# A change to a kernel

A Trainium2 kernel in Tile. Each change is traced through the code before it is run; then its result is given, and at the end why.

## The inputs

From the reference program:

~~~python
D_MODEL = 1024
BATCH = 1
SEQ = 256
DEPTH = 2
GRID_W = 64
CTX_LEN = 256
N_MIXERS = 2
NA_HEADS = 16
NA_HEAD_DIM = D_MODEL // NA_HEADS
NA_WIN_R = 8
NA_WIN_C = 16
NA_QCOLS = 16
NA_KCOLS = NA_QCOLS + NA_WIN_C
DIFF_HEADS = 8
DIFF_HEAD_DIM = 64
DIFF_V_DIM = 2 * DIFF_HEAD_DIM
Q_BLOCK = 128
ROPE_THETA = 10000.0
ROPE_AXIS_DIM = DIFF_HEAD_DIM // 2
D_FF = 2816
N_EXPERTS = 8
TOP_K = 2
D_FF_EXPERT = 3584
NORM_EPS = 1e-6
kernel_name = "hybrid_natten_diffattn_moe_dit"
_drawn_inputs = setup_inputs
def setup_inputs(seed: int = 0) -> dict:
    key = jax.random.key(seed)
    ks = iter(jax.random.split(key, 40))
    D = D_MODEL
    def nrm(shape, scale):
        return jax.random.normal(next(ks), shape, jnp.float32) * scale
    def gain(n):
        return 1.0 + nrm((n,), 0.01)
    inp = {}
    inp["x"] = nrm((BATCH, SEQ, D), 1.0)
    inp["c"] = nrm((BATCH, D), 1.0)
    inp["ctx"] = nrm((BATCH, CTX_LEN, D), 1.0)
    inp["c_ctx"] = nrm((D,), 1.0)
    inp["l0_w_ada"] = nrm((D, 6 * D), 0.5 * D ** -0.5)
    inp["l0_b_ada"] = nrm((6 * D,), 0.02)
    inp["l0_norm_mix"] = gain(D)
    inp["l0_w_qkv"] = nrm((D, 3 * D), D ** -0.5)
    inp["l0_rpb"] = nrm((NA_HEADS, 2 * NA_WIN_R - 1, 2 * NA_WIN_C - 1), 0.1)
    inp["l0_w_o"] = nrm((D, D), D ** -0.5)
    inp["l0_norm_ffn"] = gain(D)
    inp["l0_w_gate"] = nrm((D, D_FF), D ** -0.5)
    inp["l0_w_up"] = nrm((D, D_FF), D ** -0.5)
    inp["l0_w_down"] = nrm((D_FF, D), D_FF ** -0.5)
    inp["l1_w_ada"] = nrm((D, 6 * D), 0.5 * D ** -0.5)
    inp["l1_b_ada"] = nrm((6 * D,), 0.02)
    inp["l1_norm_mix"] = gain(D)
    inp["l1_w_qkv"] = nrm((D, 3 * D), D ** -0.5)
    inp["l1_lambda_q1"] = nrm((DIFF_HEAD_DIM,), 0.1)
    inp["l1_lambda_k1"] = nrm((DIFF_HEAD_DIM,), 0.1)
    inp["l1_lambda_q2"] = nrm((DIFF_HEAD_DIM,), 0.1)
    inp["l1_lambda_k2"] = nrm((DIFF_HEAD_DIM,), 0.1)
    inp["l1_subln"] = gain(DIFF_V_DIM)
    inp["l1_w_o"] = nrm((D, D), D ** -0.5)
    inp["l1_norm_ffn"] = gain(D)
    inp["l1_w_router"] = nrm((D, N_EXPERTS), D ** -0.5)
    inp["l1_w_gate"] = nrm((N_EXPERTS, D, D_FF_EXPERT), D ** -0.5)
    inp["l1_w_up"] = nrm((N_EXPERTS, D, D_FF_EXPERT), D ** -0.5)
    inp["l1_w_down"] = nrm((N_EXPERTS, D_FF_EXPERT, D), D_FF_EXPERT ** -0.5)
    inp["final_norm"] = gain(D)
    return inp
def setup_inputs(seed=0):
    import zlib
    import numpy as np
    out = dict(_drawn_inputs(seed))
    spreads = {}
    factors = {'l0_norm_mix': 8.0,
     'l0_rpb': 8.0,
     'l0_norm_ffn': 8.0,
     'l1_norm_mix': 8.0,
     'l1_lambda_q2': 5.729,
     'l1_lambda_k2': 3.778,
     'l1_subln': 64.0,
     'l1_norm_ffn': 8.0,
     'final_norm': 33.892,
     'l1_lambda_q1': 6.784,
     'l1_lambda_k1': 5.22}
    for name, (base, spread) in spreads.items():
        noise = np.random.default_rng([zlib.crc32(name.encode()), seed]).standard_normal(out[name].shape)
        drawn = base * np.exp(spread * noise) if base else spread * noise
        out[name] = __import__('jax').numpy.asarray(drawn.astype(out[name].dtype))
    for name, factor in factors.items():
        out[name] = (out[name] * factor).astype(out[name].dtype)
    return out
~~~

## The kernel

This version passes the check below. Parts that the changes do not touch are left out, as marked.

~~~python
import math
from contextlib import ExitStack
from itertools import islice
import numpy as np
import concourse.bass as bass
import concourse.tile as tile
from concourse import mybir
F32 = mybir.dt.float32
F32R = mybir.dt.float32r
I32 = mybir.dt.int32
U32 = mybir.dt.uint32
AF = mybir.ActivationFunctionType
OP = mybir.AluOpType
AX = mybir.AxisListType
D = 1024
S = 256
C = 256
T = S + C
KC = D // 128
GRID_W = 64
WIN_R, WIN_C = 8, 16
NH0 = 16
NH1 = 8
FF = 2816
NFF = FF // 128
HALF = NFF // 2
# ... lines 27 to 33 stand in the diff
ADN = (0, 1, 2, 3, 4, 5, 7)
DPULL = 3
AGU = (1,)
LAM_INIT = 0.8 - 0.6 * math.exp(-0.3 * 1)
NEG = -1.0e30
def _cols(v):
    return np.ascontiguousarray(np.asarray(v).reshape(-1, 128).T)
def _consts():
    f = np.float32
    ident = np.eye(128, dtype=f)
    upper = np.triu(np.ones((128, 128), f), 1)
    iota = np.broadcast_to(np.arange(128, dtype=f), (128, 128))
    iota8 = np.broadcast_to(np.arange(8, dtype=f), (128, 8))
    return np.concatenate([ident, upper, iota, iota8], axis=1)
def _rope():
    f = np.float32
    pos = np.arange(S)
    inv = (f(10000.0) ** (-np.arange(0, 32, 2, dtype=f) / f(32))).astype(f)
    cs, sn = np.zeros((128, S), f), np.zeros((128, S), f)
    for p in range(128):
        d = p % 64
        x = (pos // GRID_W if d < 32 else pos % GRID_W).astype(f)
        a = (x * inv[d % 16]).astype(f)
        cs[p] = np.cos(a)
        sn[p] = np.sin(a) * (-1.0 if d % 32 < 16 else 1.0)
    return np.concatenate([cs, sn], axis=1)
CO = {"ident": (0, 128), "upper": (128, 256), "iota": (256, 384), "iota8": (384, 392)}
def _bias_index():
    q = np.arange(S)
    r, c = q // GRID_W, q % GRID_W
    dr = r[None, :] - r[:, None] + WIN_R - 1
    ws = np.clip(c - WIN_C // 2, 0, GRID_W - WIN_C)
    ok = (c[None, :] >= ws[:, None]) & (c[None, :] < ws[:, None] + WIN_C)
    dc = np.where(ok, c[None, :] - c[:, None] + WIN_C - 1, 2 * WIN_C - 1)
    return dr, dc
def prep(inp):
    g = {k: np.asarray(v) for k, v in inp.items()}
    a = {}
    xt = np.concatenate([g["x"][0], g["ctx"][0]], axis=0).T
    a["xT"] = np.ascontiguousarray(xt.reshape(KC, 128, 2, S).transpose(1, 2, 0, 3))
    a["consts"] = _consts()
    a["rope"] = _rope()
    cond = np.stack([g["c"][0], g["c_ctx"]], axis=-1)
    parts = [cond.reshape(KC, 128, 2).transpose(1, 0, 2).reshape(128, 16)]
    parts += [_cols(g["l0_b_ada"]), _cols(g["l1_b_ada"])]
    parts += [_cols(g[n]) for n in ("l0_norm_mix", "l0_norm_ffn", "l1_norm_mix", "l1_norm_ffn")]
    parts += [g["l1_subln"].reshape(128, 1)]
    parts += [g["l1_w_router"].reshape(KC, 128, NE).transpose(1, 0, 2).reshape(128, KC * NE)]
    lam = np.concatenate([g["l1_lambda_q1"], g["l1_lambda_k1"], g["l1_lambda_q2"], g["l1_lambda_k2"]])
    a["lam"] = lam.reshape(1, 256)
    a["small"] = np.concatenate(parts, axis=1)
    a["rows"] = np.stack([g["final_norm"], g["l1_b_ada"][5 * D:]], axis=0)
    rpb = np.pad(g["l0_rpb"], ((0, 0), (0, 0), (0, 1)), constant_values=NEG)
    dr, dc = _bias_index()
    b = rpb[:, dr, dc]
    a["bias"] = np.ascontiguousarray(b.reshape(NH0, 2, 128, S))
    for i in (0, 1):
        w = g[f"l{i}_w_ada"].reshape(KC, 128, 3, UNIT)
        if i == 0:
            w0 = w[:, :, 0].reshape(2, 4, 128, 2, 4, 256)
            a["ada00"] = np.ascontiguousarray(w0.transpose(4, 0, 2, 1, 3, 5).reshape(4, 2, 128, UNIT))
        w = w.reshape(4, 2, 128, 3, 2, 1024)
        a[f"ada{i}"] = np.ascontiguousarray(w.transpose(3, 4, 0, 2, 1, 5).reshape(3, 8, 128, UNIT)[1 - i:])
        w = g[f"l{i}_w_qkv"].reshape(KC, 128, 3, 4, 2, 128)
        qk = w[:, :, :2].transpose(3, 4, 1, 2, 0, 5).reshape(4, 2, 128, UNIT)
        v = w[:, :, 2].transpose(2, 1, 0, 3, 4).reshape(4, 1, 128, UNIT)
        a[f"qkv{i}"] = np.ascontiguousarray(np.concatenate([qk, v], axis=1))
        w = g[f"l{i}_w_o"].reshape(2, 4, 128, 2, 4, 128)
        a[f"wo{i}"] = np.ascontiguousarray(w.transpose(0, 3, 2, 4, 1, 5).reshape(2, 2, 128, UNIT))
# ... lines 103 to 107 left out
    w = gu[..., :3072].reshape(2, NE, 4, 2, 128, 3, 4, 256)
    a["egu"] = np.ascontiguousarray(w.transpose(1, 5, 2, 4, 3, 6, 0, 7).reshape(NE, 12, 128, 2 * UNIT))
    w = gu[..., 3072:].reshape(2, NE, 2, 4, 128, 4, 128)
    a["eboth"] = np.ascontiguousarray(w.transpose(1, 2, 4, 3, 5, 0, 6).reshape(NE, 2, 128, 2 * UNIT))
    w = g["l1_w_down"].reshape(NE, 7, 4, 128, D)
    a["edown"] = np.ascontiguousarray(w.transpose(0, 1, 3, 2, 4).reshape(NE, 7, 128, 2 * UNIT))
# ... lines 114 to 122 left out
        self.on, self.work = False, []
# ... lines 124 to 136 left out
class Stream:
# ... lines 138 to 145 left out
    def order(self, units):
        self.units = units
        self.index = {u[0]: i for i, u in enumerate(units)}
    def ring(self, name, *pools):
        self.rings[name] = [p for p in pools for _ in range(p[1])]
# ... lines 151 to 154 left out
    def pair(self, name):
        ring = self.rings[name]
        i = self.count[name] % len(ring)
        if ring[i] is None:
# ... lines 159 to 172 left out
    def load_to(self, n):
        while self.loaded < min(n, len(self.units)):
            key, ap, cols, _, name = self.units[self.loaded]
            if callable(ap):
                ap = ap()
            if name not in self.rings or ap is None:
                return
            if cols > UNIT:
                t = self.pair(name)
                if t is None:
# ... lines 183 to 192 left out
    def piece(self, n):
        while self.split < min(n, len(self.units)):
# ... lines 195 to 204 left out
            c = slice(o, min(o + PIECE, cols))
            n_ = c.stop - o
# ... lines 207 to 210 left out
            self.nc.scalar.copy(h[:, :n_], r[:, c])
            later(lambda: self.nc.vector.tensor_sub(l[:, :n_], r[:, c], h[:, :n_].bitcast(F32)))
# ... lines 213 to 231 left out
    def unit(self, key, ahead=None):
        i = self.index[key]
        self.split_to(i + 1 + (self.ahead if ahead is None else ahead))
# ... lines 235 to 240 left out
def body(tc, A, out):
    nc = tc.nc
    V, SC, PE, GP = nc.vector, nc.scalar, nc.tensor, nc.gpsimd
# ... lines 244 to 303 left out
    steps = [(e, j) for e in range(NE) for j in range(4)]
# ... lines 305 to 320 left out
    units += expert_units(ORDER[0])
    def mm3(o, sH, sL, mH, mL, start, stop):
        PE.matmul(o, sH, mH, start=start, stop=False)
        PE.matmul(o, sH, mL, start=False, stop=False)
        PE.matmul(o, sL, mH, start=False, stop=stop)
    with ExitStack() as top:
        cp = top.enter_context(tc.tile_pool(name="consts", bufs=1))
# ... lines 328 to 338 left out
        ident = cst("ident")
        ones = cp.tile([128, 128], F32, name="ones")
        GP.memset(ones, 1.0)
        sil = cp.tile([128, KC, 32], F32, name="sil")
        GP.memset(sil, 0.0)
# ... lines 344 to 349 left out
        def ada_out(l, s, lo, n, src):
# ... lines 351 to 354 left out
            if s != 1 and lo <= c < lo + n:
                gn = sm(("nm" if s == 0 else "nf") + str(l))
                for v in range(2):
                    V.scalar_tensor_tensor(scal[:, l, s // 2, v], mod[:, l, s, v, c:c + 8], 1.0, gn,
                                           op0=OP.add, op1=OP.mult)
        def ada_acc(l, s, k, acc):
            w = st.raw_unit(("ada", l, s, k))
            for i in range(2):
                wk = w[:, 1024 * i:1024 * i + 1024]
                for v in range(2):
                    x = sil[:, 2 * (k % 4) + i, v:v + 1]
                    if k % 4 == 0 and i == 0:
                        V.tensor_scalar(acc[v], wk, x, None, op0=OP.mult)
                    else:
                        V.scalar_tensor_tensor(acc[v], wk, x, acc[v], op0=OP.mult, op1=OP.add)
                yield
        def ada_mm(l, s, h, psp, tag):
            p = psp.tile(None, None, tag)
            for k in range(KC):
                w = st.raw_unit(("ada", l, s, 4 * h + k // 2))
                for j in range(4):
                    PE.matmul(p[32 * j:32 * j + 32, :256], sil[:, k, :],
                              w[:, 1024 * (k % 2) + 256 * j:1024 * (k % 2) + 256 * j + 256],
                              start=(k == 0), stop=(k == KC - 1), tile_position=(0, 32 * j),
# ... lines 379 to 381 left out
            SC.copy(adas[:, :256], p[:, :256])
            yield
            p = psp.tile(None, None, tag)
            for q in range(2):
                PE.transpose(p[:, 128 * q:128 * q + 128], adas[:, 128 * q:128 * q + 128], ident)
# ... lines 387 to 389 left out
        def ada_sum(acc, psp, tag):
            p = psp.tile(None, None, tag)
            for v in range(2):
                for j in range(4):
                    PE.matmul(p[32 * j:32 * j + 32, 256 * v:256 * v + 256], ones[:, :32],
                              acc[v][:, 256 * j:256 * j + 256], start=True, stop=True,
                              tile_position=(0, 32 * j), skip_group_check=True)
            SC.copy(adas, p)
        def ada_end(l, s, h, psp, tag):
            p = psp.tile(None, None, tag)
            for q in range(4):
                PE.transpose(p[:, 128 * q:128 * q + 128], adas[:, 128 * q:128 * q + 128], ident)
# ... lines 402 to 404 left out
            if (l, s, h) == (1, 2, 1):
                for j in range(0, 4, 2):
                    p = psp.tile(None, None, tag)
                    for i in range(2):
                        PE.matmul(p[:, 256 * i:256 * i + 256],
                                  ident[:, 32 * (j + i):32 * (j + i) + 1].to_broadcast([128, 128]), adas[:, :256],
                                  start=True, stop=True)
                    c = slice(256 * j, 256 * j + 512)
                    V.tensor_add(g2r[:, c], p, g2r[:, c])
# ... lines 414 to 423 left out
        def ada00(c, psp):
            p = psp.tile(None, None, "o")
            for h in range(2):
                w = st.raw_unit(("ada00", c, h))
                for k4 in range(4):
                    k = 4 * h + k4
                    for j in range(4):
                        PE.matmul(p[32 * j:32 * j + 32, :128], sil[:, k, :],
                                  w[:, 512 * k4 + 128 * j:512 * k4 + 128 * j + 128],
                                  start=(k == 0), stop=(k == KC - 1), tile_position=(0, 32 * j),
                                  skip_group_check=True)
            t = misc.tile([128, 128], F32, name="adas0", bufs=1)
            SC.copy(t, p[:, :128])
            p = psp.tile(None, None, "pt")
            PE.transpose(p[:, :128], t, ident)
            src = p[:, :128].rearrange("r (t c x) -> r x t c", t=2, c=2, x=32)
            b = sm("b0")[:, 0:16].rearrange("r (t c) -> r t c", t=2)[:, :, 2 * c:2 * c + 2]
            cc = slice(2 * c, 2 * c + 2)
            for v in range(2):
                V.tensor_add(mod[:, 0, 0, v].rearrange("r (t c) -> r t c", t=2)[:, :, cc], src[:, v], b)
                V.scalar_tensor_tensor(scal[:, 0, 0, v, cc], mod[:, 0, 0, v, 8 + 2 * c:10 + 2 * c], 1.0,
                                       sm("nm0")[:, cc], op0=OP.add, op1=OP.mult)
# ... lines 446 to 449 left out
        def rstd(ss, n, dim, eps=None):
# ... lines 451 to 453 left out
            if eps is None:
                V.tensor_scalar(v, ss, 1.0 / dim, EPS, op0=OP.mult, op1=OP.add)
            elif isinstance(eps, list):
                for i in range(n):
                    V.scalar_tensor_tensor(v[:, i:i + 1], ss[:, i:i + 1], 1.0 / dim, eps[i],
                                           op0=OP.mult, op1=OP.add)
            else:
                V.scalar_tensor_tensor(v, ss, 1.0 / dim, eps, op0=OP.mult, op1=OP.add)
            V.tensor_scalar(y, v.bitcast(I32), -0.5, float(0x5F3759DF), op0=OP.mult, op1=OP.add)
            V.tensor_scalar(v, v, -0.5, None, op0=OP.mult)
            yf = y.bitcast(F32)
            for _ in range(3):
                for i in range(n):
                    V.scalar_tensor_tensor(t[:, i:i + 1], yf[:, i:i + 1], v[:, i:i + 1], yf[:, i:i + 1],
                                           op0=OP.mult, op1=OP.mult)
                V.scalar_tensor_tensor(yf, t, 1.5, yf, op0=OP.add, op1=OP.mult)
            return yf
        def row_bcast(r, n, p):
            for i in range(n):
                dg = misc.tile([128, 128], F32, name="dg", bufs=3)
                V.tensor_scalar(dg, ident, r[:, i:i + 1], None, op0=OP.mult)
                last = PE.matmul(p[:, 128 * i:128 * i + 128], ones, dg, start=True, stop=True)
            return last
        def warm(n, tag, after=None):
            with tc.issue_after(after.ins) if after else ExitStack():
                p = PT.tile(None, None, tag)
                for _ in range(n):
                    PE.matmul(p[:, :128], ones, ones, start=True, stop=True)
        class Norm:
# ... lines 483 to 486 left out
            def add(self, res, last):
                q = self.ss if self.first else self.sbp.tile([128, S], F32, name="sq", bufs=4)
                SC.activation(q, res, AF.Square)
                if not self.first:
                    (V if last else GP).tensor_add(self.ss, self.ss, q)
                self.first = False
            def sums(self, p, o):
                for i in range(2):
                    PE.matmul(p[:, o + i:o + i + 1], self.ss[:, 128 * i:128 * i + 128], ones[:, 0:1],
# ... lines 496 to 503 left out
            def chunk(self, l, n, k, res, h32=None, split=True):
# ... lines 505 to 507 left out
                V.scalar_tensor_tensor(t, res, scal[:, l, n, v, k:k + 1], self.rb, op0=OP.mult, op1=OP.mult)
                if h32 is not None:
                    SC.activation(h32, t, AF.Identity, bias=b, scale=1.0)
                if split:
                    c = slice(S * v, S * v + S)
                    SC.activation(hH[:, k, c], t, AF.Identity, bias=b, scale=1.0)
# ... lines 514 to 516 left out
        psp = mid.enter_context(tc.tile_pool(name="ps", bufs=1, space=bass.MemoryType.PSUM))
        class PT:
            bufs = {"mm": 3, "s": 2, "pt": 2, "o": 1}
# ... lines 520 to 522 left out
        lp = top.enter_context(tc.tile_pool(name="late", bufs=1, side="right"))
        resL = lp.tile([128, KC, S], F32, name="resL")
        g2r = lp.tile([128, D], F32, name="g2r")
# ... lines 526 to 537 left out
        with tc.tile_pool(name="x0", bufs=1) as xp:
# ... lines 539 to 545 left out
            with tc.manual_schedule(engines={mybir.EngineType.Activation}):
# ... lines 547 to 560 left out
                def first_mm(c, k):
                    for t in range(2):
                        if (c, t) not in ps1:
                            ps1[c, t] = PT.tile(None, None, "pt" if c and t else "mm")
# ... lines 565 to 581 left out
        def residual(l, n, c, p, v):
            V.scalar_tensor_tensor(rr[v][:, c], p[:, :S], gate(l, n, v)[:, c:c + 1], rr[v][:, c],
                                   op0=OP.mult, op1=OP.add)
        def wo_gen(l, oH, oL, nv):
            for n in range(KC):
                w = st.unit(("wo", l, 0, n // 4), 1 - l)
                p = PT.tile(None, None, "mm")
# ... lines 589 to 595 left out
        def wo_rest(l, oH, oL, v, after):
            nm = Norm(sc_p, v)
            tk = slice(S * v, S * v + S)
            for n in range(KC):
                w = st.unit(("wo", l, 1, n // 4))
                p = PT.tile(None, None, "mm")
# ... lines 602 to 612 left out
        at = ap_.enter_context(tc.tile_pool(name="att", bufs=1))
# ... lines 614 to 616 left out
        def evac_q(i, p, n, scale):
            rows = slice(0, 64), slice(64, 128)
            for b in range(2):
                SC.activation(QH[i][rows[b], b, :n], p[rows[b], :n], AF.Copy, scale=scale)
            for b in range(2):
                SC.activation(QH[i][rows[1 - b], b, :n], p[rows[b], :n], AF.Copy, scale=scale)
            H, L = QH[i], QL[i]
            def low():
                for b in range(2):
                    V.scalar_tensor_tensor(L[rows[b], b, :n], p[rows[b], :n], scale, H[rows[b], b, :n].bitcast(F32),
                                           op0=OP.mult, op1=OP.subtract)
# ... lines 628 to 631 left out
        def evac_k(p, kk, n0, n1):
            rows = slice(0, 64), slice(64, 128)
            for b in range(2):
                SC.copy(kk[rows[b], b, n0:n1], p[rows[b], n0:n1])
            def low():
                for b in range(2):
                    V.tensor_sub(kk[rows[1 - b], b, n0:n1], p[rows[b], n0:n1], kk[rows[b], b, n0:n1].bitcast(F32))
            later(low)
        def evac_v(l, g, half, p):
            tb = slice(2 * half, 2 * half + 2)
# ... lines 642 to 647 left out
            SC.copy(H, src)
# ... lines 649 to 655 left out
        def alloc_qk(pair, nq):
            QH[pair] = at.tile([128, 2, nq], F32R, name=f"QH{nq}", bufs=2)
            QL[pair] = at.tile([128, 2, nq], F32R, name=f"QL{nq}", bufs=2)
            for b in range(2):
                GP.memset(QL[pair][64 * (1 - b):64 * (1 - b) + 64, b].bitcast(F32), 0.0)
            KK[pair] = at.tile([128, 2, T], F32R, name="KK", bufs=2)
        def v_gen(l, g):
            w = st.unit(("qkv", l, g, 2), None if l else 0 if g else 1)
            alloc_v(l, g)
            for half in range(2):
                p = PT.tile(None, None, "mm")
                for i in range(2):
                    tb = 2 * half + i
                    o = p[:, 256 * i:256 * i + 256]
                    for k in range(KC):
                        tk = slice(128 * tb, 128 * tb + 128)
# ... lines 672 to 678 left out
        def qkv0_gen(g):
            yield from v_gen(0, g)
            for c in range(2):
# ... lines 682 to 684 left out
                for t in range(2):
                    w = unit_c(u, t)
                    p = PT.tile(None, None, "mm")
# ... lines 688 to 702 left out
        for _ in v_gen(0, 0):
# ... lines 704 to 715 left out
        def score0(i, qb):
            pair, b = divmod(i, 2)
            p = PT.tile(None, None, "s")
            scores(p, pair, b, slice(128 * qb, 128 * qb + 128), slice(0, T))
# ... lines 720 to 722 left out
            V.tensor_scalar(m[:, 1:2], m[:, 0:1], -1.0, None, op0=OP.mult)
            SC.activation(s, s, AF.Exp, bias=m[:, 1:2], scale=1.0, accum_out=m[:, 2:3])
            soft[i, qb] = (s, m)
        def score0c(i):
            pair, b = divmod(i, 2)
            p = PT.tile(None, None, "s")
            for qb in range(2):
                tk = slice(256 + 128 * qb, 384 + 128 * qb)
                scores(p[:, 256 * qb:256 * qb + 256], pair, b, tk, slice(S, T))
# ... lines 732 to 734 left out
            V.tensor_scalar(mc[:, 2:4], mc[:, 0:2], -1.0, None, op0=OP.mult)
            for qb in range(2):
                SC.activation(ec[:, qb], p[:, 256 * qb:256 * qb + 256], AF.Exp, bias=mc[:, 2 + qb:3 + qb],
                              scale=1.0, accum_out=mc[:, 4 + qb:5 + qb])
            soft[i, 2] = (ec, mc)
        def norm0(i, part):
            if not part:
                for qb in range(2):
                    s, m = soft[i, qb]
                    V.reciprocal(m[:, 3:4], m[:, 2:3])
                    V.tensor_scalar(s, s, m[:, 3:4], None, op0=OP.mult)
# ... lines 746 to 748 left out
            for qb in range(2):
                SC.activation(ec[:, qb], ec[:, qb], AF.Copy, scale=mc[:, 6 + qb:7 + qb])
        ptl = {}
        def turn0(i, hf):
# ... lines 753 to 756 left out
            for kc in range(2):
                for qb in range(2):
                    src = soft[i, 2][0][:, qb] if hf == 2 else soft[i, qb][0][:, 256 * hf:256 * hf + 256]
                    PE.transpose(p[:, kc, 128 * qb:128 * qb + 128], src[:, 128 * kc:128 * kc + 128], ident)
            SC.copy(H, p)
# ... lines 762 to 764 left out
        def value0(i, hf):
# ... lines 766 to 780 left out
            r = slice(64 * b, 64 * b + 64)
            SC.copy(o[r], p[64 * (1 - b):64 * (1 - b) + 64])
            def split():
                SC.copy(oH[r, pair], o[r])
# ... lines 785 to 789 left out
        def pull(gen, n):
            for _ in range(n):
# ... lines 792 to 797 left out
        nc.gpsimd.dma_start(lv[:, :S], A["lam"].to_broadcast([128, 256]))
        for i in range(2):
            V.tensor_tensor_reduce(lv[:, 256:320], lv[:, 128 * i:128 * i + 64], lv[:, 128 * i + 64:128 * i + 128],
                                   1.0, 0.0, OP.mult, OP.add, lamt[:, i:i + 1])
# ... lines 802 to 804 left out
        V.tensor_scalar(lamt[:, 5:6], sm("subln"), 1.0 - LAM_INIT, None, op0=OP.mult)
        load_bias(0)
        adq = chain(*[ada_mm(0, s, h, PT, "mm") for s, h in ((1, 0), (1, 1), (2, 0))])
# ... lines 808 to 834 left out
        with tc.manual_schedule(engines={mybir.EngineType.Activation}):
# ... lines 836 to 844 left out
            for i in range(NH0 + 1):
                done = 0
                for n, _ in enumerate(head0(i)):
                    to = PACE[i] * (n + 1) // 9
                    for _ in range(done, to):
# ... lines 850 to 852 left out
            for _ in range(100):
                step()
            for _ in adq:
# ... lines 856 to 872 left out
        nc.gpsimd.dma_start(g2r, A["rows"][1:2].to_broadcast([128, D]))
        aH, aL = {}, {}
        def glu(f, pg, pu):
# ... lines 876 to 881 left out
            SC.copy(aH[f], a)
# ... lines 883 to 886 left out
        for hf in range(2):
            f0 = 0
            if hf == 0:
                ps = [PT.tile(None, None, "mm" if i < 3 else "pt") for i in range(4)]
                us = [st.unit(("gu", f), 1 - f) for f in range(2)]
                for v in range(2):
                    tk = slice(S * v, S * v + S)
                    for f in range(2):
                        for t in range(2):
                            w = unit_c(us[f], t)
                            for k in range(KC):
                                mm3(ps[2 * f + t][:, tk], *w(k), hH[:, k, tk], hL[:, k, tk],
                                    k == 0, k == KC - 1)
                for f in range(2):
                    glu(f, ps[2 * f], ps[2 * f + 1])
                f0 = 2
            for f in range(f0, HALF):
                u = st.unit(("gu", hf * HALF + f))
                pp = []
                for t in range(2):
                    w = unit_c(u, t)
                    p = PT.tile(None, None, "mm")
# ... lines 909 to 914 left out
            if hf == 0:
                while (0, 2, 1) not in ada_done:
                    next(gen1)
                for c in range(KC):
                    w = st.unit(("dn", 0, 0, c))
                    p = PT.tile(None, None, "mm")
# ... lines 921 to 925 left out
            else:
                pull(gen1, 100)
                gen = iter(())
                for v in range(2):
                    nm = Norm(sc_p, v)
                    tk = slice(S * v, S * v + S)
                    for c in range(KC):
                        w = st.unit(("dn", 1, v, c))
                        p = PT.tile(None, None, "mm")
# ... lines 935 to 951 left out
        at = ap_.enter_context(tc.tile_pool(name="att1", bufs=1))
# ... lines 953 to 956 left out
        def rope(p):
# ... lines 958 to 960 left out
            SC.copy(t1, p[:, :S])
            V.stream_shuffle(sw, t1, shuf)
            V.tensor_mul(t2, p[:, :S], trig[:, :S])
            GP.tensor_mul(sw, sw, trig[:, S:])
            GP.tensor_add(t2, t2, sw)
# ... lines 966 to 973 left out
        def qkv1_gen(g):
            for c in range(2):
# ... lines 976 to 978 left out
                for t in range(2):
                    w = unit_c(u, t)
                    p = PT.tile(None, None, "mm")
# ... lines 982 to 988 left out
        def first_qkv1():
            us = st.unit(("qkv", 1, 0, 0)), st.unit(("qkv", 1, 0, 1), 0)
            tiles = [(c, t) for c in range(2) for t in range(2)]
            ps = {ct: PT.tile(None, None, "mm" if i < 3 else "pt") for i, ct in enumerate(tiles)}
            for v in range(2):
                tk = slice(S * v, S * v + S)
                for c, t in tiles:
                    if t >= v:
                        for k in range(KC):
                            mm3(ps[c, t][:, tk], *unit_c(us[c], t)(k), hH[:, k, tk], hL[:, k, tk],
                                k == 0, k == KC - 1)
            for c in range(2):
                alloc_qk(c, S)
                for t in range(2):
                    qk1(c, ps[c, t], t)
            for _ in v_gen(1, 0):
# ... lines 1005 to 1008 left out
        def stage_a1(i):
            a = {}
            for qb in range(2):
                tk = slice(128 * qb, 128 * qb + 128)
                es, m = [], at.tile([128, 8], F32, name="m8", bufs=4)
                for b in range(2):
                    p = PT.tile(None, None, "s")
                    scores(p, i, b, tk, slice(0, T))
                    V.tensor_reduce(m[:, b:b + 1], p, axis=AX.X, op=OP.max)
                    V.tensor_scalar(m[:, 2 + b:3 + b], m[:, b:b + 1], -0.125, None, op0=OP.mult)
                    e = at.tile([128, T], F32, name="sx1", bufs=5)
                    SC.activation(e, p, AF.Exp, bias=m[:, 2 + b:3 + b], scale=0.125,
# ... lines 1021 to 1024 left out
        def stage_b1(i):
# ... lines 1026 to 1028 left out
            for qb in range(2):
                (e0, e1), m = a[qb]
                V.reciprocal(m[:, 6:7], m[:, 5:6])
                V.scalar_tensor_tensor(m[:, 7:8], m[:, 6:7], lamt[:, 4:5], m[:, 4:5], op0=OP.mult, op1=OP.mult)
                V.scalar_tensor_tensor(e0, e1, m[:, 7:8], e0, op0=OP.mult, op1=OP.add)
                V.scalar_tensor_tensor(m[:, 0:1], m[:, 4:5], EPS, m[:, 4:5], op0=OP.mult, op1=OP.mult)
            for hf in range(2):
                p = PT.tile(None, None, "pt").rearrange("p (k q) -> p k q", k=2)
                for kc in range(2):
                    for qb in range(2):
                        kk = 2 * hf + kc
                        PE.transpose(p[:, kc, 128 * qb:128 * qb + 128],
                                     a[qb][0][0][:, 128 * kk:128 * kk + 128], ident)
                SC.copy(H[:, 2 * hf:2 * hf + 2], p)
# ... lines 1043 to 1047 left out
        def stage_c1(i):
# ... lines 1049 to 1051 left out
            vc = slice(128 * c, 128 * c + 128)
# ... lines 1053 to 1057 left out
            SC.activation(o, p[:, :S], AF.Copy, scale=lamt[:, 5:6])
            ohd[i] = (o, q)
        def stage_d1(i, *fill):
            o, q = ohd.pop(i)
            p = PT.tile(None, None, "o")
            for tb in range(2):
                last = PE.matmul(p[:, 256 + tb:257 + tb], q[:, 128 * tb:128 * tb + 128], ones[:, 0:1],
# ... lines 1065 to 1072 left out
            SC.copy(oH[:, i, :S], o)
            V.tensor_sub(oL[:, i, :S], o, oH[:, i, :S].bitcast(F32))
        wra = op_.tile([128, KC, NE], F32, name="wra")
        rcst = op_.tile([128, NE], F32, name="rcst")
        wr = sm("router").rearrange("p (k e) -> p k e", k=KC)
        V.tensor_mul(wra, wr, scal[:, 1, 1, 0].unsqueeze(2).to_broadcast([128, KC, NE]))
        p = PT.tile(None, None, "o")
        for k in range(KC):
            PE.matmul(p[:, :NE], shift(1, 1, 0)[:, k:k + 1].to_broadcast([128, 128]), wr[:, k],
                      start=(k == 0), stop=(k == KC - 1))
        V.tensor_copy(rcst, p[:, :NE])
# ... lines 1084 to 1107 left out
        def wo_part(n, k0, k1):
            if n not in pw:
                pw[n] = PT.tile(None, None, "s" if n in (3, 4) else "mm")
# ... lines 1111 to 1132 left out
        def turn(n):
# ... lines 1134 to 1136 left out
            for tb in range(2):
                r = resL[:, n, 128 * tb:128 * tb + 128]
                PE.transpose(by_token[tb][:, 128 * c:128 * c + 128], r, ident)
            last = PE.matmul(pr[:NE, :S], wra[:, n], resL[:, n], start=(n == 0), stop=(n == KC - 1))
# ... lines 1141 to 1160 left out
        SC.copy(cum[:, 0], cst("upper"))
        SC.copy(cum[:, 1], ones)
        lg, mx, ix, o1, o2, gt, mk, rk = (rt[:, :, 8 * i:8 * i + 8] for i in range(8))
        lgT = adas[:NE, :S]
        SC.copy(lgT, pr[:NE, :S])
        pr = PT.tile(None, None, "s")
        for tb in range(2):
            PE.transpose(pr[:, 8 * tb:8 * tb + 8], lgT[:, 128 * tb:128 * tb + 128], ident[:NE, :NE])
        warm(24, "mm", last)
# ... lines 1170 to 1172 left out
        for tb in range(2):
            V.scalar_tensor_tensor(lg[:, tb], pr[:, 8 * tb:8 * tb + 8], rn[:, tb:tb + 1], rcst, op0=OP.mult, op1=OP.add)
        for tb in range(2):
# ... lines 1176 to 1179 left out
        for tb in range(2):
# ... lines 1181 to 1187 left out
        hT = resL.rearrange("p k s -> p (k s)").rearrange("p (b d) -> p b d", b=2)
        for tb in range(2):
            SC.activation(hT[:, tb, :512], y[:, tb, :512], AF.Copy, scale=rn[:, tb:tb + 1])
        for tb in range(2):
            SC.activation(hT[:, tb, 512:], by_token[tb], AF.Copy, scale=rn[:, tb:tb + 1])
        for tb in range(2):
            SC.copy(y[:, tb, 512:], by_token[tb])
        V.tensor_copy(mk, mkr.bitcast(F32))
        V.tensor_copy(rk, pk[:, 0:16].rearrange("p (b e) -> p b e", b=2))
        ep = top.enter_context(tc.tile_pool(name="exp", bufs=1, side="right"))
# ... lines 1198 to 1200 left out
        dis, scat, xg = {}, {}, {}
        blocks, order = list(BLOCKS[0]), list(ORDER[0])
        banks = {n: [PT.tile(None, None, n) for _ in range(c)] for n, c in PT.bufs.items()}
        used = dict.fromkeys(banks, 0)
        aTs, xgs = ([ep.tile(shape, F32, name=f"{n}{i}") for i in range(2)]
                    for n, shape in (("aT", [128, 2, 3, 128]), ("xg", [128, KC, 96])))
        scats = [ep.tile([128, S], F32R, name=f"scat{i}") for i in range(2)]
        oe = [low[:, 1536:], ep.tile([128, 512], F32, name="oe")]
        def bank(n):
            used[n] += 1
            return banks[n][(used[n] - 1) % len(banks[n])]
        def slots_of(e):
            return 32 * blocks[e]
# ... lines 1214 to 1218 left out
        def slots(e, d, n):
            p = bank("o")
            for tb in range(2):
                PE.transpose(p[:n, 128 * tb:128 * tb + 128], d[:, tb], ident)
            scat[e] = scats[turn_of[e] % 2]
            SC.copy(scat[e][:n], p[:n, :256])
        def gather_half(hf, d, u, tag, n):
            p = bank(tag)
            for c in range(4):
                k = 4 * hf + c
                for tb in range(2):
                    PE.matmul(p[:, n * c:n * c + n], hT[:, tb, 128 * k:128 * k + 128], d[:, tb],
                              start=(tb == 0), stop=(tb == 1))
            for c in range(4):
                k = 4 * hf + c
                a, b, pc = scal[:, 1, 1, 0, k:k + 1], shift(1, 1, 0)[:, k:k + 1], p[:, n * c:n * c + n]
                if hf:
                    SC.activation(u[:, k, :n], pc, AF.Identity, bias=b, scale=a)
                else:
                    V.tensor_scalar(u[:, k, :n], pc, a, b, op0=OP.mult, op1=OP.add)
        def gather(e):
            xg[e] = xgs[turn_of[e] % 2]
            for hf in range(2):
                gather_half(hf, dis[e], xg[e], ("o", "pt")[hf], slots_of(e))
        def natural(pd, tiles):
            for g in range(4):
                r = slice(32 * g, 32 * g + 32)
                c = slice(256 * g, 256 * g + 256)
                for b, p in enumerate(pd):
                    V.tensor_mul(tiles[g // 2][32 * b:32 * b + 32, 256 * (g % 2):256 * (g % 2) + 256], p[r], g2r[r, c])
                if g % 2:
                    yield
        def collect(e, pd):
            n = slots_of(e)
            for hf, _ in enumerate(natural(pd, oe)):
                c = slice(512 * hf, 512 * hf + 512)
                SC.copy(eH[:n, c], oe[hf][:n])
                V.tensor_sub(eL[:n, c], oe[hf][:n], eH[:n, c].bitcast(F32))
        def add_rows(e, p, tb, c):
            V.scalar_tensor_tensor(y[:, tb, c], p, gts[:, tb, e:e + 1], y[:, tb, c], op0=OP.mult, op1=OP.add)
        def scatter(e, hf):
            c = slice(512 * hf, 512 * hf + 512)
            n = slots_of(e)
            for tb in range(2):
                p = bank(("o", "pt")[tb])
                s = scat[e][:n, 128 * tb:128 * tb + 128]
                PE.matmul(p, s, eH[:n, c], start=True, stop=False)
                PE.matmul(p, s, eL[:n, c], start=False, stop=True)
                add_rows(e, p, tb, c)
        turn_of = {e: t for t, e in enumerate(order)}
        rk1 = mp.tile([128, 2, 8], F32, name="rk1")
        rks = mp.tile([128, 2, 8], F32, name="rks")
        V.scalar_tensor_tensor(rk1, rk, 1.0, mk, op0=OP.add, op1=OP.mult)
        V.tensor_scalar(rks, rk1, -1.0, None, op0=OP.add)
        dis[0] = dispatch(0, rks, slots_of(0))
# ... lines 1274 to 1279 left out
        def first_gates():
            slots(0, dis[0], slots_of(0))
            pk = bank("o")
            for tb in range(2):
                PE.matmul(pk[:, :8], ones, mk[:, tb], start=(tb == 0), stop=(tb == 1))
# ... lines 1285 to 1287 left out
            V.scalar_tensor_tensor(key[:, 0], cnt, 8.0, i8, op0=OP.mult, op1=OP.subtract)
# ... lines 1289 to 1292 left out
            V.tensor_scalar(key[:, 2], key[:, 2], 0.0, float(NE - 1), op0=OP.max, op1=OP.min)
            V.tensor_copy(ordi, key[:, 2])
            expert.extend(nc.values_load(ordi[0:1, r:r + 1], engines=[mybir.EngineType.SP], min_val=0,
                                         max_val=NE - 1) for r in range(1, NE))
            pm = mp.tile([128, 8, 8], F32, name="pm")
            px = mp.tile([128, 8, 8], F32, name="px")
            V.tensor_tensor(pm, i8.unsqueeze(1).to_broadcast([128, 8, 8]),
                            key[:, 2].unsqueeze(2).to_broadcast([128, 8, 8]), op=OP.is_equal)
            def placed(o, x):
                V.tensor_tensor(px, pm, x.unsqueeze(1).to_broadcast([128, 8, 8]), op=OP.mult)
# ... lines 1303 to 1312 left out
            for tb in range(2):
                V.tensor_scalar(gt[:, tb], o1[:, tb], gs[:, tb, 3:4], None, op0=OP.mult)
                V.scalar_tensor_tensor(gt[:, tb], o2[:, tb], gs[:, tb, 4:5], gt[:, tb], op0=OP.mult, op1=OP.add)
                placed(gts[:, tb], gt[:, tb])
            placed(key[:, 3], cnt)
            V.memset(caps[:, 0:6], 96.0)
            V.memset(caps[:, 6:8], 64.0)
            V.tensor_scalar(key[:, 4, 0:1], key[:, 3, 4:5], 64.0, -32.0, op0=OP.is_le, op1=OP.mult)
            V.tensor_scalar(caps[:, 4:6], caps[:, 4:6], key[:, 4, 0:1], None, op0=OP.add)
            V.tensor_sub(key[:, 4], key[:, 3], caps)
            V.tensor_scalar(key[:, 4], key[:, 4], 0.0, None, op0=OP.max)
            V.tensor_reduce(key[:, 0, 0:1], key[:, 4], axis=AX.X, op=OP.max)
            V.tensor_copy(cnti[:, 1:2], key[:, 0, 0:1])
            V.scalar_tensor_tensor(key[:, 0, 0:1], key[:, 3, 4:5], -64.0, key[:, 0, 0:1], op0=OP.add, op1=OP.max)
            V.tensor_copy(cnti[:, 0:1], key[:, 0, 0:1])
        act = {}
        pds = {}
        turned = {}
        def quarters(out, w, lhs, rhs, c0, start):
            for g in range(4):
                PE.matmul(out[32 * g:32 * g + 32, :w], lhs(g), rhs[:, c0 + w * g:c0 + w * g + w],
                          start=start, stop=False, tile_position=(0, 32 * g), skip_group_check=True)
        def gate_up(e, j, hf, ps):
            if j < 3:
                keys, w = [("egu", e, 4 * j + 2 * hf + u) for u in range(2)], 512
            else:
                keys, w = [("eboth", e, hf)], 256
            parts = [(key, i, c0) for key in keys for i in range(2) for c0 in range(0, UNIT, 4 * w)]
            for x, (key, i, c0) in enumerate(parts):
                k = 4 * hf + x
                r = st.raw_unit(key)[i]
                for b in range(blocks[e]):
                    quarters(ps[b], w, lambda g: xg[e][:, k, 32 * b:32 * b + 32], r, c0, k == 0)
        def transposes(i):
            e, j = at(i)
            nb, w = blocks[e], 256 if j < 3 else 128
            s = act.pop(i)
            t = turned[i] = aTs[i % 2]
            for q in range(w // 128):
                p = bank("pt")
                for b in range(nb):
                    PE.transpose(p[:, 128 * b:128 * b + 128], s[:, b * w + 128 * q:b * w + 128 * q + 128], ident)
                (SC.copy if q else V.tensor_copy)(t[:, q, :nb], p[:, :128 * nb].rearrange("p (b s) -> p b s", b=nb))
        def down(i):
            e, j = at(i)
            nb = blocks[e]
            t = turned.pop(i)
            if j == 0:
                pa = bank("s")
                pds[e] = [pa[:, :256], pa[:, 256:512]]
                if nb > 2:
                    pds[e].append(bank("s")[:, :256])
            p = pds[e]
            for u in range(2 if j < 3 else 1):
                r = st.raw_unit(("edown", e, 2 * j + u))
                for f in range(4):
                    g, q = divmod(4 * u + f, 2 if j < 3 else 1)
                    for b in range(nb):
                        quarters(p[b], 256, lambda _: t[:, q, b, 32 * g:32 * g + 32], r[f // 2], D * (f % 2),
                                 j == 0 and u == 0 and f == 0 and b != 1)
        def at(i):
            return order[steps[i][0]], steps[i][1]
        def run(i0, i1):
            for i in range(i0, i1):
                e, j = at(i)
                t = steps[i][0]
                n_ = order[t + 1] if t + 1 < NE else None
                l_ = order[t - 1] if t else None
                nb = blocks[e]
                s = ess[i % 2]
                ps = [bank("mm") for _ in range(nb)]
                gate_up(e, j, 0, ps)
                if i:
# ... lines 1386 to 1391 stand in the diff
                    slots(n_, dis[n_], slots_of(n_))
                elif j == 3 and n_ is not None:
                    gather(n_)
                gate_up(e, j, 1, ps)
                w = 256 if j < 3 else 128
                for b, p in enumerate(ps):
                    o = s[:, w * b:w * b + w]
                    SC.activation(o, p[:, :w], AF.Silu)
                    V.tensor_mul(o, o, p[:, w:2 * w])
                act[i] = s
                if i:
# ... lines 1403 to 1425 stand in the diff
            fin, z = two if len(two) == 2 else (two[0][:, :UNIT], two[0][:, UNIT:])
            fin, z = fin[:, :D], z.rearrange("p (b d) -> p b d", b=2)
            nc.sync.dma_start(fin, A["rows"][0:1].to_broadcast([128, D]))
            ss = ep.tile([128, 4], F32, name="fss")
            for hf, _ in zip(range(2), halves):
# ... lines 1431 to 1447 stand in the diff
            run(0, 4)
        kept = [dict(d) for d in (act, pds, turned, xg, dis, scat)]
        kept_st = st.loaded, dict(st.raw), dict(st.count), dict(used)
        def rest(a):
            blocks[:], order[:] = BLOCKS[a], ORDER[a]
            turn_of.update({e: t for t, e in enumerate(order)})
            for d, k in zip((act, pds, turned, xg, dis, scat), kept):
                d.clear()
                d.update(k)
            st.loaded, st.raw, st.count = kept_st[0], dict(kept_st[1]), dict(kept_st[2])
            used.update(kept_st[3])
            st.order(units[:dense_units] + expert_units(order))
            with tc.manual_schedule(engines=pes):
                run(4, len(steps))
                i = len(steps) - 1
                transposes(i)
                down(i)
                final_norm(y, last_expert(order[-1], pds.pop(order[-1])))
        def past():
            rk2 = ep.tile([128, 2, 8], F32, name="rk2")
            xof = st.fixed["moe", 0][0]
            bufs = [st.fixed["moe", i] for i in range(1, 5)]
            def load(n, e, u):
                bufs.append(bufs.pop(0))
                return st.load_pair(bufs[-1], of_rank(n, e, u))
            for more in range(2):
                for e in range(NE):
                    V.tensor_scalar(rk2[:, :, e:e + 1], rks[:, :, e:e + 1], caps[:, e:e + 1], -128.0 * more,
                                    op0=OP.subtract, op1=OP.add)
                    d = dispatch(e, rk2, 128)
                    slots(e, d, 128)
                    xo = xof[:, :D].rearrange("p (k s) -> p k s", k=KC)
                    for hf in range(2):
                        gather_half(hf, d, xo, "o", 128)
                    pd = [bank("s") for n in range(2)]
                    for j in range(7):
                        pp = [bank("mm") for t in range(2)]
                        n, w, nu = ("egu", 256, 4) if j < 6 else ("eboth", 128, 2)
                        for u in range(nu):
                            both = load(n, e, (4 * (j // 2) if j < 6 else 0) + u)
                            for x in range(KC // nu):
                                i, c0 = divmod(8 * w * x, UNIT)
                                r = both[i][:, c0:c0 + 8 * w].rearrange("p (g t c) -> p t g c", g=4, t=2)
                                k = KC // nu * u + x
                                gs = slice(2 * (j % 2), 2 * (j % 2) + 2) if j < 6 else slice(0, 4)
                                for t in range(2):
                                    PE.matmul(pp[t].rearrange("p (g c) -> p g c", c=w), xo[:, k], r[:, t, gs],
                                              start=(k == 0), stop=(k == KC - 1))
                        s = ess[0][:, :512]
                        SC.activation(s, pp[0], AF.Silu)
                        V.tensor_mul(s, s, pp[1])
                        p = bank("mm")
                        for f in range(4):
                            PE.transpose(p[:, 128 * f:128 * f + 128], s[:, 128 * f:128 * f + 128], ident)
                        aT = ess[1][:, :512]
                        SC.copy(aT, p)
                        r = load("edown", e, j)
                        for f in range(4):
                            for hf in range(2):
                                q = D * (f % 2) + 512 * hf
                                PE.matmul(pd[hf], aT[:, 128 * f:128 * f + 128], r[f // 2][:, q:q + 512],
                                          start=(j == 0 and f == 0), stop=(j == 6 and f == 3))
                    for hf in range(2):
                        c = slice(512 * hf, 512 * hf + 512)
                        V.tensor_mul(oe[hf], pd[hf], g2r[:, c])
                        for tb in range(2):
                            p = bank("o")
                            PE.matmul(p, scat[e][:, 128 * tb:128 * tb + 128].bitcast(F32), oe[hf], start=True, stop=True)
                            add_rows(e, p, tb, c)
            final_norm(y, iter(range(2)))
        more = nc.values_load(cnti[0:1, 0:1], min_val=0, max_val=S)
# ... lines 1519 to 1537 left out
~~~

## The check

Each version is built for the chip and then run in the instruction-level simulator with its race detector on. The run must end, and the outputs must be finite and agree with the reference within bounds. A version can fail by a data race, a semaphore race, a deadlock, NaN or inf, wrong values, a read of memory that it has not written, or a refusal by the build. The simulator fills memory that was never written with NaN and refuses most reads of bytes that still belong to an earlier tile. Tile gives a tile its slot at its first write; tiles of one tag take their slots in the order in which the code first writes them, while other ready work may be reordered; a deadlock over slots is found when the kernel is built.

## Change 1, to the kernel above

~~~diff
--- before.py
+++ after.py
@@ -27,7 +27,7 @@
 NE = 8
 FE = 3584
 BLOCKS = ((3, 3, 3, 3, 2, 2, 2, 2), (3, 3, 3, 3, 3, 3, 2, 2))
-ORDER = ((0, 7, 1, 6, 2, 5, 3, 4), (0, 7, 1, 2, 6, 3, 4, 5))
+ORDER = ((0, 7, 1, 6, 2, 5, 3, 4), (0, 7, 1, 2, 3, 4, 5, 6))
 EPS = 1e-6
 UNIT = 2048
 PIECE = 1024
@@ -1386,6 +1386,8 @@
                     transposes(i - 1)
                 if j in (1, 2) and l_ is not None:
                     scatter(l_, j - 1)
+                if j == 2 and n_ is None:
+                    last_rows(e)
                 if j == 1 and n_ is not None:
                     dis[n_] = dispatch(n_, rks, slots_of(n_))
                 if j == 2 and n_ is not None:
@@ -1403,23 +1405,38 @@
                     down(i - 1)
                     if j == 0:
                         collect(l_, pds.pop(l_))
+        quarter = xgs[(NE - 2) % 2].rearrange("p k s -> p (k s)")
+        scq, g2q, oq = quarter[:, :512], quarter[:, 512:], oe[0]
+        def last_rows(e):
+            d = dis[e]
+            p = bank("o")
+            for b in range(2):
+                for tb in range(2):
+                    o = 256 * b + 128 * tb
+                    four = oe[1][:, o:o + 128]
+                    V.tensor_copy(four.rearrange("p (g s) -> p g s", g=4),
+                                  d[:, tb, 32 * b:32 * b + 32].unsqueeze(1).to_broadcast([128, 4, 32]))
+                    PE.transpose(p[:, o:o + 128], four, ident)
+            SC.copy(scq, p)
+            for g in range(4):
+                SC.copy(g2q[32 * g:32 * g + 32], g2r[32 * g:32 * g + 32, 256 * g:256 * g + 256])
         def last_expert(e, pd):
-            n = slots_of(e)
             idle = bank("pt")
-            def keep(m):
-                for _ in range(m):
-                    PE.matmul(idle[:, :128], ones, ones, start=True, stop=True)
-            keep(9)
-            ps = {}
-            for hf, _ in enumerate(natural(pd, oe)):
-                for tb in range(2):
-                    p = ps[hf, tb] = bank("mm" if hf or tb else "o")
-                    PE.matmul(p, scat[e][:n, 128 * tb:128 * tb + 128].bitcast(F32), oe[hf][:n], start=True, stop=True)
-                if not hf:
-                    keep(3)
+            for _ in range(4):
+                PE.matmul(idle[:, :128], ones, ones, start=True, stop=True)
+            for b, p in enumerate(pd):
+                V.tensor_mul(oq[:, 256 * b:256 * b + 256], p, g2q)
+            ps = [bank("mm" if g else "o") for g in range(4)]
+            for tb in range(2):
+                for b in range(2):
+                    for g in range(4):
+                        r, o = slice(32 * g, 32 * g + 32), 256 * b + 128 * tb
+                        PE.matmul(ps[g][:, 256 * tb:256 * tb + 256], scq[r, o:o + 128], oq[r, 256 * b:256 * b + 256],
+                                  start=(b == 0), stop=(b == 1), tile_position=(32 * g, 0))
             for hf in range(2):
                 for tb in range(2):
-                    add_rows(e, ps[hf, tb], tb, slice(512 * hf, 512 * hf + 512))
+                    for g in (2 * hf, 2 * hf + 1):
+                        add_rows(e, ps[g][:, 256 * tb:256 * tb + 256], tb, slice(256 * g, 256 * g + 256))
                 yield
         def final_norm(y, halves):
             two = st.pair("moe")
@@ -1431,17 +1448,16 @@
                 c = slice(512 * hf, 512 * hf + 512)
                 for tb in range(2):
                     SC.activation(adas, y[:, tb, c], AF.Square, accum_out=ss[:, 2 * hf + tb:2 * hf + tb + 1])
-                    GP.tensor_mul(z[:, tb, c], y[:, tb, c], fin[:, c])
+                    if not hf:
+                        GP.tensor_mul(z[:, tb, c], y[:, tb, c], fin[:, c])
             V.tensor_scalar(ss[:, 0:2], ss[:, 0:2], 1.0 / D, EPS, op0=OP.mult, op1=OP.add)
             r = rstd(ss[:, 2:4], 2, D, ss[:, 0:2])
             for tb in range(2):
-                for hf in range(2):
-                    c = slice(512 * hf, 512 * hf + 512)
-                    if tb:
-                        SC.activation(z[:, tb, c], z[:, tb, c], AF.Copy, scale=r[:, tb:tb + 1])
-                    else:
-                        V.tensor_scalar(z[:, tb, c], z[:, tb, c], r[:, tb:tb + 1], None, op0=OP.mult)
-                    (SC if tb else nc.sync).dma_start(out[0, 128 * tb:128 * tb + 128, c], z[:, tb, c])
+                rows = slice(128 * tb, 128 * tb + 128)
+                V.scalar_tensor_tensor(z[:, tb, 512:], y[:, tb, 512:], r[:, tb:tb + 1], fin[:, 512:], op0=OP.mult, op1=OP.mult)
+                nc.sync.dma_start(out[0, rows, 512:], z[:, tb, 512:])
+                SC.activation(z[:, tb, :512], z[:, tb, :512], AF.Copy, scale=r[:, tb:tb + 1])
+                (SC if tb else nc.sync).dma_start(out[0, rows, :512], z[:, tb, :512])
         first_gates()
         pes = {mybir.EngineType.PE, mybir.EngineType.Activation, mybir.EngineType.DVE}
         with tc.manual_schedule(engines=pes):
~~~

### Trace

1. The hunks.
- `ORDER[1]` becomes (0,7,1,2,3,4,5,6); it feeds `order`, `turn_of`, the parities of `xgs` and `scats`, and `expert_units`.
- `run` calls `last_rows(e)` at `j == 2` of the last expert (step i = 30).
- New views: `quarter` = `xgs[0]` flattened to [128,768], `scq` = columns 0:512, `g2q` = 512:768, `oq` = `oe[0]`. `last_rows` writes `oe[1]`, bank "o", `scq`, `g2q`. `last_expert` is rewritten with four row tiles into banks "o", "mm", "mm", "mm".
- `final_norm`: GpSimd multiplies only the half `hf == 0`; the upper half becomes one VectorE op; four output DMAs.

2. Does the last expert have two blocks? `last_rows` and `for b in range(2)` assume so. Path 0 ends on expert 4, `BLOCKS[0][4] = 2`. Path 1 now ends on expert 6, `BLOCKS[1][6] = 2`. The old order ended on 5 with 3 blocks, which `oq[:, 512:768]` would have overrun. The prefix (0,7) is unchanged, so the state saved in `kept` after `run(0, 4)` (`dis[7]`, `xg[7]`, `scat[7]`) fits both paths. `caps` is indexed by rank, not by turn. Lines 305 to 320 (`expert_units`) are left out. Adjacent three-block experts already stood side by side as (3,4,5).

3. Is `xgs[0]` free at i = 30? `xg[e] = xgs[turn_of[e] % 2]`. Turn 6 uses `xgs[0]`; its last reader is `gate_up(e, 3, 1, ps)` at i = 27. Turn 7 uses `xgs[1]`, gathered at i = 27 and read through i = 31. No `gather` follows, since `n_` is None. The shape 8 × 96 = 768 = 512 + 256 fits exactly. The writes to `scq` and `g2q` follow the PE reads as a write-after-read on one tile, which Tile tracks. `past()` uses `xof`, not `xgs`.

4. Is `oe[1]` free as scratch? `collect(l_, ...)` at i = 28 writes `oe` and copies it into `eH`/`eL`; the matmuls of `scatter` read only `eH`, `eL` and `scat`. So `oe[1]` is dead from i = 28, and `four` may overwrite it. Its columns `o` = 0, 128, 256, 384 fill [128,512]. `oe[0]` = `low[:, 1536:]` was written over columns 0:512 by `natural` before, so `oq[:, 0:512]` lies inside it.

5. Contents of `scq`. `d[:, tb]` is [token, 64 slots]. `four[tok, 32g+s] = d[tok, tb, 32b+s]` for g = 0..3; the read has a zero step on a free dim, the write names each element once. After the transpose, `p[32g+s, 256b+128tb+tok]` holds the same. `four` is fp32 and `ident` is the full 128×128, as in the transposes of `adas`. `SC.copy(scq, p)` reads all 512 columns, and all four transposes wrote them. `dis[e]` was set at i = 25 (`j == 1` of turn 6); no `dispatch` follows in `run`, so no slot of it is taken over before `last_rows` reads it. The body of `dispatch` (lines 1214 to 1218) is left out; `gather_half` feeds `d` to a matmul beside fp32 `hT`, so it is a plain fp32 operand.

6. Bank "o" has one buffer. At i = 30 the order is `scatter(l_, 1)` (tb 0 in bank "o", read by `add_rows`), then the transposes of `last_rows`, then `SC.copy`. Each is the same tile touched by a different engine, so Tile orders them. No accumulation group stays open there: `scatter` closes with `stop=True` before the transposes come.

7. `g2q[32g:32g+32] = g2r[32g:32g+32, 256g:256g+256]`. Source and destination start on the same quadrant. `g2r` is complete on all partitions (broadcast DMA plus the `(1, 2, 1)` add). In `pd[b]`, `quarters` puts column group g on partitions 32g..32g+31, which is the pairing `natural` used with `g2r[r, c]`. So `oq[32g+s, 256b+c]` = gated output of slot 32b+s, column 256g+c. `V.tensor_mul` has one PSUM input and one SBUF input, which is legal. Unused slots carry finite values times zero in `scq`, as before.

8. Banks in `last_expert`. `ps[0]` = "o"; three calls of `bank("mm")` on three buffers give three distinct tiles. The Trainium skill, "TensorE: Matmul & The Clock Gate", says matmuls in distinct row groups run concurrently, and "PSUM — Partial Sum Buffer" says different row tiles must not write one bank at once. Here each row tile g has its own bank, so the four concurrent matmuls do not collide among themselves.

9. Could a row tile collide with an earlier full-array write in the same bank? Bank "o": the last PE write is the transpose group, separated from `ps[0]` by the ScalarE read and its write-after-read wait. Banks "mm": the last PE writes are `gate_up` at i = 30 and 31, each followed by `Silu` and `tensor_mul` reads that the new writes wait for. `idle` is a "pt" bank and is never a target of a row tile. All gaps hold a cross-engine wait.

10. Accumulation bits, for one g. Order: (tb0,b0) start, columns 0:256; (tb0,b1) adds; (tb1,b0) start, columns 256:512, clears the bits of the whole bank but not the data; (tb1,b1) adds on the bits its own start set. The tb0 group is closed before the second start, so nothing is overwritten. The result is sum over b and s of `d[tok, tb, 32b+s] * out[32b+s, 256g+c]`, the old scatter product.

11. Tile position. `scq[r, ...]` and `oq[r, ...]` both start at partition 32g, the output at partition 0, and `tile_position=(32 * g, 0)` matches both; K = 32, M = 128, N = 256, fp32 operands. The skill lists row position 96 as usable and measures four row tiles. The call lacks `skip_group_check`, but groups in each bank are sequential, never interleaved. `scq` and `g2q` are fp32 tiles read as fp32.

12. `add_rows`: hf 0 covers g = 0,1 (columns 0:512) for both tb, then yields; hf 1 covers 512:1024. VectorE reads of a bank wait on that bank's PE writes. `zip(range(2), halves)` pulls twice, matching the two yields, so every column is added once before it is squared.

13. `final_norm`. The lower half of `z` is written by GpSimd, scaled by ScalarE in place, then stored. The upper half is written whole by `scalar_tensor_tensor` as `(y * r) * fin`, with `y`, `fin` and the pointer `r` all starting at partition 0. No read of unwritten `z` remains. The four DMAs cover disjoint parts of `out`. The sum of squares is untouched, and the `past()` path uses the same function with a finished `y`.

14. Weighing. No step found a fault. The riskiest new access is the row-tiled matmul group, closed by `ps = [bank("mm" if g else "o") for g in range(4)]`, which gives a bank per row tile, and by `tb` being the outer loop, which keeps groups sequential. Next is the reuse of `xgs[0]`, closed by the turn parity in `gather`. Residual risk lies in a builder check on the new matmuls or in lines left out. The version is expected to pass.

Verdict before the run: it passes the check (chance of passing: 80 in 100).

### Result

The version passed the check. It also gave the right result on a Trainium2 chip.

## Why change 1 passed

A near version failed with a data race:

~~~text
PsumBankConflict: PSUM bank conflict (core 0): PE WRITE(ps_o_9022) and the earlier PE WRITE(ps_o_9022) both use PSUM bank 0, partitions 0-31, and nothing orders them: the earlier instruction is PE instruction #10335 and engine PE is only synchronized with PE instructions through #10329. PSUM collision: two Tensor Engine matmuls from different row tiles (stationary operands at SBUF partitions 0 and 32, tiling mode 32x128) write the same PSUM bank quadrant (partitions 0-127 and 0-127) without ordering. The PE array runs different row tiles of one tiling mode concurrently; on trn2 this is NRT error 1004 (PSUM_COLLISION) at 4 or more fp32 columns per matmul and silently wrong sums at 1-2 columns [cut]
~~~

From that version to this one (the hunks that bear on the fault; 2 others are left out):

~~~diff
--- before.py
+++ after.py
@@ -1427,17 +1427,15 @@
             for b, p in enumerate(pd):
                 V.tensor_mul(oq[:, 256 * b:256 * b + 256], p, g2q)
-            ps = {}
+            ps = [bank("mm" if g else "o") for g in range(4)]
+            for tb in range(2):
+                for b in range(2):
+                    for g in range(4):
+                        r, o = slice(32 * g, 32 * g + 32), 256 * b + 128 * tb
+                        PE.matmul(ps[g][:, 256 * tb:256 * tb + 256], scq[r, o:o + 128], oq[r, 256 * b:256 * b + 256],
+                                  start=(b == 0), stop=(b == 1), tile_position=(32 * g, 0))
             for hf in range(2):
                 for tb in range(2):
-                    p = ps[hf, tb] = bank("mm" if hf or tb else "o")
-                    for g in range(2):
-                        r = slice(64 * hf + 32 * g, 64 * hf + 32 * g + 32)
-                        for b in range(2):
-                            o = 256 * b + 128 * tb
-                            PE.matmul(p[:, 256 * g:256 * g + 256], scq[r, o:o + 128], oq[r, 256 * b:256 * b + 256],
-                                      start=(b == 0), stop=(b == 1), tile_position=(64 * hf + 32 * g, 0))
-            for hf in range(2):
-                for tb in range(2):
-                    add_rows(e, ps[hf, tb], tb, slice(512 * hf, 512 * hf + 512))
+                    for g in (2 * hf, 2 * hf + 1):
+                        add_rows(e, ps[g][:, 256 * tb:256 * tb + 256], tb, slice(256 * g, 256 * g + 256))
                 yield
         def final_norm(y, halves):
~~~

The weak place is the new matmul group in `last_expert`, which runs four row tiles with `tile_position=(32 * g, 0)`. The deciding rule is in the Trainium skill, "PSUM — Partial Sum Buffer", and the message repeats it: different row tiles must not write one PSUM bank at once.

`ps = [bank("mm" if g else "o") for g in range(4)]` gives each g its own bank: one "o" and the three "mm" buffers (`"mm": 3`). All four matmuls into `ps[g]` come from the row tile at partition 32g.

The near version chose banks per `(hf, tb)`. At hf = 0, tb = 0 it took "o" and wrote it from `g = 0` and `g = 1`, stationary operands at partitions 0 and 32. That is the pair in the message, two PE writes of `ps_o_9022`. Disjoint columns `256 * g` did not help, since the collision goes by bank and quadrant and both outputs span partitions 0-127. Message and skill agree: error 1004 from 4 fp32 columns up, and these matmuls have 256.

With both `tb` halves in one bank, the outer `tb` loop lets each `b` pair finish before the next `start=(b == 0)` clears the bank's bits. The reverse nesting is not run.

The trace in hindsight. The forecast was right. Step 8 decided it, one bank per row tile; step 10 closed the accumulation bits.

Step 2 says of a three-block last expert "which `oq[:, 512:768]` would have overrun", and the printed lines bear it out although the width of `low` is not printed: `V.tensor_mul(oe[hf], pd[hf], g2r[:, c])` in `past` takes `oe[0]` whole beside a slice of `g2r` that is 512 columns wide, and with three blocks `for b, p in enumerate(pd)` in `last_expert` reaches b = 2. In addition, `for b in range(2)` would drop the third block.

Steps 2, 4 and 5 rested on left-out lines (`expert_units`, `low`, `dispatch`). The pass settles the doubt over the missing `skip_group_check`. Which of the two `ORDER` paths executed is not shown.

To carry over. When a change splits a matmul into row tiles with `tile_position=(32 * g, 0)`, list the PSUM bank that each row tile writes and check that no two row tiles share one without a wait between them; disjoint columns of one bank do not suffice.
